# Rescheduling the second gate projection and the gathered-row fetches inside the dense value phase

A Trainium2 kernel in Tile, reviewed for correctness before it was run.

## The reference

~~~python
import math
import jax
import jax.numpy as jnp
from jax import lax
import numpy as np
D_MODEL = 2048
BATCH = 1
SEQ = 512
DEPTH = 1
D_SSM = D_MODEL // 2
D_ATT = D_MODEL - D_SSM
SSM_HEADDIM = 64
SSM_HEADS = D_SSM // SSM_HEADDIM
SSM_GROUPS = 2
SSM_HPG = SSM_HEADS // SSM_GROUPS
SSM_STATE = 128
CONV_WIDTH = 4
CHUNK = 128
D_CONV = D_SSM + 2 * SSM_GROUPS * SSM_STATE
ATT_HEADDIM = 64
ATT_HEADS = D_ATT // ATT_HEADDIM
ATT_KV_HEADS = 2
ATT_QPK = ATT_HEADS // ATT_KV_HEADS
WINDOW = 128
D_KV = ATT_KV_HEADS * ATT_HEADDIM
PEER_HEADS = 8
PEER_KEYS = 128
PEER_EXPERTS = PEER_KEYS * PEER_KEYS
PEER_TOPK = 16
PEER_QDIM = 256
PEER_HALF = PEER_QDIM // 2
PEER_TOKEN_BLOCK = 128
N_MOD = 6
ALPHA = (2.0 * DEPTH) ** 0.25
BETA = (8.0 * DEPTH) ** -0.25
EPS = 1e-5
SPLIT_IDX = (D_SSM,
             D_SSM + D_CONV,
             D_SSM + D_CONV + SSM_HEADS,
             D_SSM + D_CONV + SSM_HEADS + D_ATT,
             D_SSM + D_CONV + SSM_HEADS + D_ATT + D_KV)
D_IN = SPLIT_IDX[-1] + D_KV
kernel_name = "hybrid_ssd_swa_peer_deepnorm_adaln"
def layer_norm(x, g, b):
    xf = x.astype(jnp.float32)
    mu = jnp.mean(xf, axis=-1, keepdims=True)
    var = jnp.mean(jnp.square(xf - mu), axis=-1, keepdims=True)
    return ((xf - mu) * lax.rsqrt(var + EPS) * g.astype(jnp.float32) + b.astype(jnp.float32)).astype(x.dtype)
def rms_norm(x, g):
    xf = x.astype(jnp.float32)
    return xf * lax.rsqrt(jnp.mean(jnp.square(xf), axis=-1, keepdims=True) + EPS) * g.astype(jnp.float32)
def causal_dwconv(x, w, b):
    out = lax.conv_general_dilated(
        x, w[:, None, :].astype(x.dtype), window_strides=(1,), padding=[(CONV_WIDTH - 1, 0)],
        dimension_numbers=('NWC', 'WIO', 'NWC'), feature_group_count=x.shape[-1])
    return out + b.astype(x.dtype)
def ssd_chunked(xh, dt, A, Bm, Cm):
    b, s = xh.shape[:2]
    nc = s // CHUNK
    xh = xh.reshape(b, nc, CHUNK, SSM_GROUPS, SSM_HPG, SSM_HEADDIM)
    dt = dt.reshape(b, nc, CHUNK, SSM_GROUPS, SSM_HPG)
    Bm = Bm.reshape(b, nc, CHUNK, SSM_GROUPS, SSM_STATE)
    Cm = Cm.reshape(b, nc, CHUNK, SSM_GROUPS, SSM_STATE)
    a_cum = jnp.cumsum(dt * A, axis=2)
    a_t = jnp.moveaxis(a_cum, 2, -1)
    seg = a_t[..., :, None] - a_t[..., None, :]
    causal = jnp.tril(jnp.ones((CHUNK, CHUNK), dtype=bool))
    decay = jnp.exp(jnp.where(causal, seg, -jnp.inf))
    cb = jnp.einsum('bclgn,bcsgn->bcgls', Cm, Bm)
    w = cb[:, :, :, None] * decay * jnp.moveaxis(dt, 2, -1)[..., None, :]
    y_diag = jnp.einsum('bcgrls,bcsgrp->bclgrp', w, xh)
    decay_to_end = jnp.exp(a_cum[:, :, -1:] - a_cum)
    states = jnp.einsum('bclgn,bclgr,bclgrp->bcgrpn', Bm, decay_to_end * dt, xh)
    chunk_decay = jnp.exp(a_cum[:, :, -1])
    def step(h, inp):
        st, dec = inp
        return dec[..., None, None] * h + st, h
    h0 = jnp.zeros((b, SSM_GROUPS, SSM_HPG, SSM_HEADDIM, SSM_STATE), jnp.float32)
    _, prev = lax.scan(step, h0, (jnp.moveaxis(states, 1, 0), jnp.moveaxis(chunk_decay, 1, 0)))
    prev = jnp.moveaxis(prev, 0, 1)
    y_off = jnp.einsum('bclgn,bcgrpn,bclgr->bclgrp', Cm, prev, jnp.exp(a_cum))
    return (y_diag + y_off).reshape(b, s, SSM_GROUPS, SSM_HPG, SSM_HEADDIM)
def sliding_window_sink_attention(q, k, v, sinks):
    f32 = jnp.float32
    b, s, _ = q.shape
    nb = s // WINDOW
    qh = q.astype(f32).reshape(b, nb, WINDOW, ATT_KV_HEADS, ATT_QPK, ATT_HEADDIM) * (ATT_HEADDIM ** -0.5)
    kh = k.astype(f32).reshape(b, nb, WINDOW, ATT_KV_HEADS, ATT_HEADDIM)
    vh = v.astype(f32).reshape(b, nb, WINDOW, ATT_KV_HEADS, ATT_HEADDIM)
    def with_prev(t):
        prev = jnp.concatenate([jnp.zeros_like(t[:, :1]), t[:, :-1]], axis=1)
        return jnp.concatenate([prev, t], axis=2)
    kb, vb = with_prev(kh), with_prev(vh)
    scores = jnp.einsum('bnqhrd,bnshd->bnhrqs', qh, kb)
    qi = jnp.arange(WINDOW)[:, None]
    kj = jnp.arange(2 * WINDOW)[None, :]
    dist = qi + WINDOW - kj
    band = (dist >= 0) & (dist < WINDOW)
    block_ids = jnp.arange(nb)[:, None, None]
    mask = band[None] & ((block_ids > 0) | (kj >= WINDOW)[None])
    scores = jnp.where(mask[None, :, None, None], scores, -jnp.inf)
    sink = sinks.astype(f32).reshape(ATT_KV_HEADS, ATT_QPK)[None, None, :, :, None, None]
    m = jnp.maximum(jnp.max(scores, axis=-1, keepdims=True), sink)
    p = jnp.exp(scores - m)
    denom = jnp.sum(p, axis=-1, keepdims=True) + jnp.exp(sink - m)
    o = jnp.einsum('bnhrqs,bnshd->bnqhrd', p / denom, vb)
    return o.reshape(b, s, D_ATT)
def hybrid_mixer(h, w_in, conv_w, conv_b, dt_bias, a_log, d_skip, ssm_norm_g, sinks, att_norm_g, w_out):
    f32 = jnp.float32
    b, s, _ = h.shape
    proj = h @ w_in
    z, xbc, dt_raw, q, k, v = jnp.split(proj, list(SPLIT_IDX), axis=-1)
    xbc = jax.nn.silu(causal_dwconv(xbc, conv_w, conv_b))
    xs, Bm, Cm = jnp.split(xbc, [D_SSM, D_SSM + SSM_GROUPS * SSM_STATE], axis=-1)
    dt = jax.nn.softplus(dt_raw.astype(f32) + dt_bias.astype(f32))
    A = -jnp.exp(a_log.astype(f32))
    xh = xs.astype(f32).reshape(b, s, SSM_GROUPS, SSM_HPG, SSM_HEADDIM)
    y = ssd_chunked(xh, dt.reshape(b, s, SSM_GROUPS, SSM_HPG), A.reshape(SSM_GROUPS, SSM_HPG),
                    Bm.astype(f32).reshape(b, s, SSM_GROUPS, SSM_STATE),
                    Cm.astype(f32).reshape(b, s, SSM_GROUPS, SSM_STATE))
    y = y + d_skip.astype(f32).reshape(SSM_GROUPS, SSM_HPG)[..., None] * xh
    y_ssd = rms_norm(y.reshape(b, s, D_SSM) * jax.nn.silu(z.astype(f32)), ssm_norm_g)
    y_att = rms_norm(sliding_window_sink_attention(q, k, v, sinks), att_norm_g)
    return jnp.concatenate([y_ssd, y_att], axis=-1).astype(h.dtype) @ w_out
def peer(h, w_q, sub_keys, u_tab, v_tab):
    f32 = jnp.float32
    b, s, d = h.shape
    blocks = h.reshape(-1, PEER_TOKEN_BLOCK, d)
    keys = sub_keys.astype(f32)
    def block(hb):
        t = hb.shape[0]
        q = (hb @ w_q).astype(f32).reshape(t, PEER_HEADS, 2, PEER_HALF)
        sc = jnp.einsum('thcd,hcnd->thcn', q, keys)
        val, idx = lax.top_k(sc, PEER_TOPK)
        cand = val[..., 0, :, None] + val[..., 1, None, :]
        cand_idx = idx[..., 0, :, None] * PEER_KEYS + idx[..., 1, None, :]
        best, pos = lax.top_k(cand.reshape(t, PEER_HEADS, PEER_TOPK * PEER_TOPK), PEER_TOPK)
        expert = jnp.take_along_axis(cand_idx.reshape(t, PEER_HEADS, PEER_TOPK * PEER_TOPK), pos, axis=-1)
        g = jax.nn.softmax(best, axis=-1)
        u = u_tab[expert]
        a = jnp.einsum('td,thkd->thk', hb, u)
        wgt = (g * jax.nn.gelu(a.astype(f32), approximate=False)).astype(hb.dtype)
        return jnp.einsum('thk,thkd->td', wgt, v_tab[expert])
    return lax.map(block, blocks).reshape(b, s, d)
def setup_inputs(seed: int = 0) -> dict:
    key = jax.random.key(seed)
    ks = jax.random.split(key, 24)
    f32 = jnp.float32
    L = DEPTH
    def nrm(k, shape, scale):
        return jax.random.normal(k, shape, f32) * scale
    x = nrm(ks[0], (BATCH, SEQ, D_MODEL), 1.0)
    c = nrm(ks[1], (BATCH, D_MODEL), 1.0)
    w_ada = nrm(ks[2], (L, D_MODEL, N_MOD * D_MODEL), 0.5 * D_MODEL ** -0.5)
    b_ada = nrm(ks[3], (L, N_MOD * D_MODEL), 0.01)
    w_in = nrm(ks[4], (L, D_MODEL, D_IN), D_MODEL ** -0.5)
    w_in = w_in.at[:, :, SPLIT_IDX[-1]:].multiply(BETA)
    conv_w = nrm(ks[5], (L, CONV_WIDTH, D_CONV), CONV_WIDTH ** -0.5)
    conv_b = nrm(ks[6], (L, D_CONV), 0.02)
    dt0 = jnp.exp(jax.random.uniform(ks[7], (L, SSM_HEADS), f32, math.log(1e-3), math.log(1e-1)))
    dt_bias = dt0 + jnp.log(-jnp.expm1(-dt0))
    a_log = jnp.log(jax.random.uniform(ks[8], (L, SSM_HEADS), f32, 1.0, 16.0))
    d_skip = 1.0 + nrm(ks[9], (L, SSM_HEADS), 0.02)
    ssm_norm_g = 1.0 + nrm(ks[10], (L, D_SSM), 0.02)
    attn_sinks = nrm(ks[11], (L, ATT_HEADS), 0.5)
    attn_norm_g = 1.0 + nrm(ks[12], (L, D_ATT), 0.02)
    w_out = nrm(ks[13], (L, D_SSM + D_ATT, D_MODEL), BETA * (D_SSM + D_ATT) ** -0.5)
    ln1_g = 1.0 + nrm(ks[14], (L, D_MODEL), 0.02)
    ln1_b = nrm(ks[15], (L, D_MODEL), 0.02)
    peer_w_q = nrm(ks[16], (L, D_MODEL, PEER_HEADS * PEER_QDIM), D_MODEL ** -0.5)
    peer_sub_keys = nrm(ks[17], (L, PEER_HEADS, 2, PEER_KEYS, PEER_HALF), PEER_HALF ** -0.5)
    peer_u = nrm(ks[18], (L, PEER_EXPERTS, D_MODEL), D_MODEL ** -0.5)
    peer_v = nrm(ks[19], (L, PEER_EXPERTS, D_MODEL), BETA)
    ln2_g = 1.0 + nrm(ks[20], (L, D_MODEL), 0.02)
    ln2_b = nrm(ks[21], (L, D_MODEL), 0.02)
    return {'x': x, 'c': c, 'w_ada': w_ada, 'b_ada': b_ada, 'w_in': w_in, 'conv_w': conv_w,
            'conv_b': conv_b, 'dt_bias': dt_bias, 'a_log': a_log, 'd_skip': d_skip,
            'ssm_norm_g': ssm_norm_g, 'attn_sinks': attn_sinks, 'attn_norm_g': attn_norm_g,
            'w_out': w_out, 'ln1_g': ln1_g, 'ln1_b': ln1_b, 'peer_w_q': peer_w_q,
            'peer_sub_keys': peer_sub_keys, 'peer_u': peer_u, 'peer_v': peer_v,
            'ln2_g': ln2_g, 'ln2_b': ln2_b}
def reference(x, c, w_ada, b_ada, w_in, conv_w, conv_b, dt_bias, a_log, d_skip, ssm_norm_g,
              attn_sinks, attn_norm_g, w_out, ln1_g, ln1_b, peer_w_q, peer_sub_keys, peer_u,
              peer_v, ln2_g, ln2_b):
    for l in range(DEPTH):
        mod = jax.nn.silu(c) @ w_ada[l] + b_ada[l]
        shift1, scale1, gate1, shift2, scale2, gate2 = [m[:, None, :] for m in jnp.split(mod, N_MOD, axis=-1)]
        h = x * (1.0 + scale1) + shift1
        y = hybrid_mixer(h, w_in[l], conv_w[l], conv_b[l], dt_bias[l], a_log[l], d_skip[l],
                         ssm_norm_g[l], attn_sinks[l], attn_norm_g[l], w_out[l])
        x = layer_norm(ALPHA * x + gate1 * y, ln1_g[l], ln1_b[l])
        h = x * (1.0 + scale2) + shift2
        y = peer(h, peer_w_q[l], peer_sub_keys[l], peer_u[l], peer_v[l])
        x = layer_norm(ALPHA * x + gate2 * y, ln2_g[l], ln2_b[l])
    return x
_first_inputs = setup_inputs
def setup_inputs(seed=0):
    import zlib
    import numpy as np
    out = dict(_first_inputs(seed))
    spreads = {}
    factors = {'b_ada': 4.423,
     'conv_b': 8.0,
     'd_skip': 8.0,
     'ssm_norm_g': 8.0,
     'attn_sinks': 8.0,
     'attn_norm_g': 8.0,
     'ln2_g': 2.875,
     'ln2_b': 2.765}
    for name, (base, spread) in spreads.items():
        noise = np.random.default_rng([zlib.crc32(name.encode()), seed]).standard_normal(out[name].shape)
        drawn = base * np.exp(spread * noise) if base else spread * noise
        out[name] = jnp.asarray(drawn.astype(out[name].dtype))
    for name, factor in factors.items():
        out[name] = (out[name] * factor).astype(out[name].dtype)
    return out
_narrow_inputs = setup_inputs
def setup_inputs(seed=0):
    out = dict(_narrow_inputs(seed))
    wider = {'d_skip': 4.18, 'ssm_norm_g': 4.71, 'attn_norm_g': 4.5, 'ln2_g': 3.23, 'ln2_b': 3.24}
    for name, times in wider.items():
        mean = out[name].mean()
        out[name] = (mean + times * (out[name] - mean)).astype(out[name].dtype)
    return out
_drawn_inputs = setup_inputs
def setup_inputs(seed=0):
    import zlib
    import numpy as np
    out = dict(_drawn_inputs(seed))
    spreads = {}
    factors = {}
    for name, (base, spread) in spreads.items():
        noise = np.random.default_rng([zlib.crc32(name.encode()), seed]).standard_normal(out[name].shape)
        drawn = base * np.exp(spread * noise) if base else spread * noise
        out[name] = jnp.asarray(drawn.astype(out[name].dtype))
    for name, factor in factors.items():
        out[name] = (out[name] * factor).astype(out[name].dtype)
    return out
~~~

## The kernel before

This version passed the check below.

Parts that the change does not touch are left out, as marked.

~~~python
import math
from contextlib import ExitStack, nullcontext
import numpy as np
import concourse.bass as bass
import concourse.tile as tile
from concourse import mybir
from concourse.masks import make_identity
F32 = mybir.dt.float32
F32R = mybir.dt.float32r
F16 = mybir.dt.float16
I32 = mybir.dt.int32
U32 = mybir.dt.uint32
AF = mybir.ActivationFunctionType
ALU = mybir.AluOpType
AX = mybir.AxisListType
PSUM = bass.MemoryType.PSUM
P = 128
S = 512
D = 2048
NK = D // P
NB = S // P
H = 16
ALPHA = 2.0 ** 0.25
EPS = 1e-5
NEG = -1.0e30
LOW = -3.0e38
WAVE = ((0, 4), (4, 4), (8, 4), (12, 2), (14, 2))
SHARE = (4, 4, 8, 8)
RATE_X = 2
RATE_Z = 2.5
RATE_S = 0.6
EARLY_Q = 6
TAIL = ((0, 1, 2), (0, 1), ())
G_SCALE = 32768.0
REST = 6
GB = 1
T0 = GB * P
ND = NB - GB
NT = S - T0
X = 32
XG = P // X
NU = NT - X
LENS = [16 // (r + 1) for r in range(8)]
NC = sum(LENS) + 8
U0 = 9
U1 = 112
C_C = 0
C_BADA = 16
C_CW = C_BADA + 64
C_CB = C_CW + 48
C_D = C_CB + 12
C_GS = C_D + 8
C_GA = C_GS + 8
C_L1G = C_GA + 8
C_L1B = C_L1G + 16
NCOL = C_L1B + 16
# ... lines 57 to 75 left out
class Tags:
    def __init__(self, pool, default=2, **bufs):
        self.pool, self.default, self.bufs, self.alias = pool, default, bufs, {}
    def tile(self, shape, dt, name, tag):
        tag = self.alias.get(tag, tag)
        return self.pool.tile(shape, dt, name=name, tag=tag, bufs=self.bufs.get(tag, self.default))
class Ring:
# ... lines 83 to 86 left out
    def tile(self, shape, dt, name, tag):
# ... lines 88 to 90 left out
        return pool.tile(shape, dt, name=name, tag=slot, bufs=1)
def body(ctx, tc, I, out, dbg=None):
    nc = tc.nc
    V, A, G, T = nc.vector, nc.scalar, nc.gpsimd, nc.tensor
    def dump(name, ap):
        if dbg is not None and name in dbg:
            nc.sync.dma_start(dbg[name], ap)
    ps = Ring()
    psp = ctx.enter_context(tc.tile_pool(name="psp", bufs=1, space=PSUM))
# ... lines 100 to 104 left out
    const = ctx.enter_context(tc.tile_pool(name="const", bufs=1))
    hp = ctx.enter_context(tc.tile_pool(name="hp", bufs=1))
    stp = ctx.enter_context(tc.tile_pool(name="stp", bufs=1))
    st = Ring()
    front = ExitStack()
    rawp = front.enter_context(tc.tile_pool(name="rawp", bufs=1))
# ... lines 111 to 114 left out
    cols = const.tile([P, NCOL], F32, name="cols")
    nc.sync.dma_start(cols, I["cols"])
    smallr = const.tile([P, 48], F32, name="smallr")
    nc.scalar.dma_start(smallr, I["small"].to_broadcast([P, 48]))
    ident = const.tile([P, P], F32, name="ident")
    make_identity(nc, ident)
    ones = const.tile([P, P], F32, name="ones")
    G.memset(ones, 1.0)
    triu = const.tile([P, P], F32, name="triu")
    G.affine_select(triu, ones, pattern=[[1, P]], compare_op=ALU.is_ge, fill=0.0, base=0, channel_multiplier=-1)
    iota = const.tile([P, P], F32, name="iota")
    G.iota(iota, pattern=[[1, P]], base=0, channel_multiplier=0, allow_small_or_imprecise_dtypes=True)
    iota16 = const.tile([P, P], F16, name="iota16")
    V.tensor_copy(iota16, iota)
    shift1 = const.tile([P, 16], F32, name="shift1")
    scale1 = const.tile([P, 16], F32, name="scale1")
    shift2 = const.tile([P, 16], F32, name="shift2")
    scale2 = const.tile([P, 16], F32, name="scale2")
    cs = const.tile([P, 16], F32, name="cs")
# ... lines 134 to 145 left out
    ct_ = const.tile([P, 16], F32, name="ct_")
    ch = const.tile([P, 16], F32, name="ch")
# ... lines 148 to 150 left out
    def split(st, raw, shape, tag, gain=None):
        hi = st.tile(shape, F32R, name="hi", tag=tag + "hi")
        lo = st.tile(shape, F32R, name="lo", tag=tag + "lo")
# ... lines 154 to 165 left out
    def rsq(pool, v, n, scale, tag):
        b = pool.tile([P, n], F32, name="rb", tag=tag + "b")
        t = pool.tile([P, n], F32, name="rt", tag=tag + "t")
        w = pool.tile([P, n], F32, name="rw", tag=tag + "w")
# ... lines 170 to 177 left out
    def ada(st, ps, ac, m, slot, dst, plus=None, pieces=((0, 1024), (1024, 1024)), n=1, tag="rawa"):
        for c0, w in pieces:
            acc = ac.tile([P, w], F32, name="acc", tag="ada")
            for k0 in range(0, 16, n):
                raw = st.tile([P, n, w], F32, name="wa", tag=tag)
                nc.sync.dma_start(raw, I["w_ada"][k0 * P:(k0 + n) * P, m * D + c0:m * D + c0 + w].rearrange(
                    "(k p) c -> p k c", p=P))
                for kt in range(k0, k0 + n):
                    with tc.issue_after(pace[0]):
                        if kt == 0:
                            V.tensor_scalar(acc, raw[:, 0, :], cs[:, 0:1], None, ALU.mult)
                        else:
                            V.scalar_tensor_tensor(acc, raw[:, kt - k0, :], cs[:, kt:kt + 1], acc, ALU.mult, ALU.add)
                    if n == 1 or kt % 2:
                        yield
            if plus is not None:
                pc = ps.tile([P, 512], F32, name="pc", tag="pc")
# ... lines 195 to 200 left out
            for j in range(w // 512):
                osl = slice(c0 + j * 512, c0 + (j + 1) * 512)
                row = ac.tile([1, 512], F32, name="grow", tag="pre")
                with tc.issue_after(pace[0]):
                    nc.scalar.dma_start(row, I["bg"][slot:slot + 1, osl])
                pc = ps.tile([P, 512], F32, name="pc", tag="pc")
                T.matmul(pc[0:1, :], ones[:, 0:1], acc[:, j * 512:(j + 1) * 512], start=True, stop=True)
                V.tensor_tensor(row, pc[0:1, :], row, ALU.add)
                nc.scalar.dma_start(dst[:, osl], row)
    def run(gen):
        for _ in gen:
            pass
    pace = [None]
    def pump(gen, n):
        for _ in range(n):
            if next(gen, gen) is gen:
                return
    with ExitStack() as sa:
        mx = sa.enter_context(tc.tile_pool(name="mx", bufs=1))
        rt = Tags(sa.enter_context(tc.tile_pool(name="rt", bufs=2)), bT=1, cT=1, xdt=1, btok=1, cbm=1, hst=1, sc=1, sq=2, ada=1)
        win = I["w_in"]
        hhi = hp.tile([P, NK, S], F32R, name="hhi", tag="ahi")
        hlo = hp.tile([P, NK, S], F32R, name="hlo", tag="alo")
        turn = [0]
        def early(m, slot, dst, plus, d0, n):
            w, c0, step = n * P, d0 * P, 16 // n
            mv = SHARE[d0 // 4]
            acc = rt.tile([P, w], F32, name="acc", tag="ada")
            pc = ps.tile([P, 512], F32, name="pc", tag="pc")
            for k0 in range(0, NK, step):
                pool, tag = ((rt, "xdt"), (rt, "sc"), (mx, "ya0"), (mx, "ya1"))[turn[0] % 4]
                turn[0] += 1
                raw = pool.tile([P, step, w], F32, name="wa", tag=tag)
# ... lines 234 to 244 left out
            row = rt.tile([1, w], F32, name="erow", tag="pre")
# ... lines 246 to 254 left out
        def modulate(d0, n):
            for k in range(d0, d0 + n):
                xr = rt.tile([P, S], F32, name="xr", tag="t0")
# ... lines 258 to 260 left out
        def partgemm(src, ps_tile, k0, n, tag="raw"):
            raw = st.tile([P, n, P], F32, name="wi", tag=tag)
# ... lines 263 to 268 left out
        def colgemm(src, ps_tile, rate):
            for half in range(2):
                partgemm(src, ps_tile, half * 8, 8)
                due[0] += rate
                pump(rest, int(due[0]))
                due[0] -= int(due[0])
        def modrest():
# ... lines 276 to 280 left out
        yssd = mx.tile([P, 8, S], F32, name="yssd")
        hcw = mx.tile([P, 60], F32, name="hcw")
        V.tensor_scalar(hcw, cols[:, C_CW:C_CW + 60], 0.5, None, ALU.mult)
        def conv_silu(ci, pst, dst):
            pre = rt.tile([P, S + 3], F32, name="pre", tag="pre")
            G.memset(pre[:, 0:3], 0.0)
            A.copy(pre[:, 3:], pst)
            u = rt.tile([P, S], F32, name="cu", tag="t0")
# ... lines 289 to 291 left out
            th = rt.tile([P, S], F32, name="th", tag="t1")
# ... lines 293 to 295 left out
        def group_tiles(g):
            gt_["bT"] = rt.tile([P, S], F32, name="bT", tag="bT")
            gt_["cT"] = rt.tile([P, S], F32, name="cT", tag="cT")
            return [gt_["bT"], gt_["cT"]] + [yssd[:, g * 4 + j, :] for j in range(4)]
        dsts = group_tiles(0)
        kT = mx.tile([P, P + S], F32, name="kT")
        G.memset(kT[:, :P], 0.0)
        pieces = WAVE
        run(ada1(*pieces[0]))
        modulate(*pieces[0])
        wave = [ps.tile([P, 512], F32, name=f"pw{i}", tag=("acc", "acc", "s", "s", "po", "m", "m")[i]) for i in range(7)]
        for q, (d0, n) in enumerate(pieces):
            end = q + 1 == len(pieces)
            ahead = iter(()) if end else ada1(*pieces[q + 1])
            for i in range(7):
                partgemm(win[i if i < 6 else 12], wave[i], d0, n, ("raw", "rawa")[i % 2])
                pump(ahead, 1)
                if end and i < 6:
                    conv_silu(i, wave[i], dsts[i])
                elif end:
                    A.copy(kT[:, P:], wave[i])
            if not end:
                run(ahead)
                modulate(*pieces[q + 1])
        vtok = mx.tile([P, NB, P], F32, name="vtok")
        dt = mx.tile([P, NB, H], F32, name="dt")
        pv = [ps.tile([P, 512], F32, name=f"pv{b}", tag="ssmm"[b]) for b in range(NB)]
        for qd in range(4):
            raw = st.tile([P, 4, 256], F32, name="wv", tag="raw")
# ... lines 325 to 334 left out
        sp = [mx.tile([P, NB, H], F32, name=f"sp{i}") for i in range(4)]
# ... lines 336 to 349 left out
        an = mx.tile([P, H], F32, name="an")
        A.activation(an, smallr[:, H:2 * H], AF.Exp)
        da = mx.tile([P, NB, H], F32, name="da")
        V.scalar_tensor_tensor(da, dt, -1.0, an[:, None, :].to_broadcast([P, NB, H]), ALU.mult, ALU.mult)
        acol = mx.tile([P, NB, H], F32, name="acol")
        dte = mx.tile([P, NB, H], F32, name="dte")
        cd = mx.tile([P, NB, H], F32, name="cd")
        daf = da.rearrange("p c h -> p (c h)")
        pc = ps.tile([P, 512], F32, name="pc", tag="m")
# ... lines 359 to 365 left out
        pr = ps.tile([P, 512], F32, name="pr", tag="m")
        for b in range(NB):
            T.matmul(pr[:H, b * P:(b + 1) * P], da[:, b, :], triu, start=True, stop=True)
        asplit = mx.tile([P, S], F32R, name="asplit")
        pick = mx.tile([P, H], F32R, name="pick")
# ... lines 371 to 375 left out
        def ssd_tokens(i):
            g = ssd["g"]
            src = ssd["bT"] if i == 0 else yssd[:, g * 4 + i - 2, :]
            pt = ps.tile([P, 512], F32, name="pt", tag="m")
            for b in range(NB):
                T.transpose(pt[:, b * P:(b + 1) * P], src[:, b * P:(b + 1) * P], ident)
            if i == 0:
                btok, cbm = ssd["btok"], ssd["cbm"]
                V.tensor_copy(btok.rearrange("p c n -> p (c n)"), pt)
                pcb = ps.tile([P, 512], F32, name="pcb", tag="m")
# ... lines 386 to 396 left out
        def ssd_begin(g, bT, cT):
            ssd.update(g=g, bT=bT, cT=cT)
            ssd["xdt"] = rt.tile([P, NB, S], F32, name="xdt", tag="xdt")
            ssd["btok"] = rt.tile([P, NB, P], F32, name="btok", tag="btok")
            ssd["cbm"] = rt.tile([P, NB, P], F32, name="cbm", tag="cbm")
            ssd["hst"] = rt.tile([P, 3, S], F32, name="hst", tag="hst")
        def ssd_states():
            g, xdt, hst = ssd["g"], ssd["xdt"], ssd["hst"]
            for b in range(NB - 1):
                xd = rt.tile([P, S], F32, name="xd", tag="t0")
                V.tensor_tensor(xd.rearrange("p (r q) -> p r q", q=64), xdt[:, b, :].rearrange("p (r q) -> p r q", q=64),
                                dte[:, b, g * 8:g * 8 + 8].unsqueeze(2).to_broadcast([P, 8, 64]), ALU.mult)
                pst = ps.tile([P, 512], F32, name="pst", tag="m")
# ... lines 410 to 412 left out
                else:
                    hm = rt.tile([P, S], F32, name="hm", tag="t1")
# ... lines 415 to 418 left out
        def ssd_heads(j):
            g, xdt, hst, cbm, cT = ssd["g"], ssd["xdt"], ssd["hst"], ssd["cbm"], ssd["cT"]
            py = ps.tile([P, 512], F32, name="py", tag="po")
            for r in range(2):
                h = g * 8 + j * 2 + r
                pa = ps.tile([P, 512], F32, name="par", tag="s")
                T.matmul(pa, pick[:48, h:h + 1].to_broadcast([48, P]), asplit[:48, :], start=True, stop=True)
                e = rt.tile([P, S], F32, name="e", tag="e")
# ... lines 427 to 430 left out
                ct = rt.tile([P, 3 * P], F32, name="ct", tag="ct")
# ... lines 432 to 446 left out
        for n, i in enumerate((2, 3, 4, 5, 0, 1)):
            if n == 4:
                dsts = group_tiles(1)
            pa = ps.tile([P, 512], F32, name="pa", tag="acc")
# ... lines 451 to 454 left out
        ya = [mx.tile([P, 4, S], F32, name=f"ya{i}", tag=f"ya{i}") for i in range(2)]
        yatt = [ya[i // 4][:, i % 4, :] for i in range(8)]
        mask = mx.tile([P, 2, 256], F32, name="mask")
# ... lines 458 to 462 left out
        rsum = mx.tile([P, 8], F32, name="rsum")
        sums = {0: [], 4: []}
        def square_sum(c, y):
            n = len(sums[c])
            sq = mx.tile([P, S], F32, name="sqa", tag=f"sqa{c}") if n == 0 else rt.tile([P, S], F32, name="sq", tag="sq")
# ... lines 468 to 471 left out
            if n == 7:
                pc = ps.tile([P, 512], F32, name="pq", tag="m")
# ... lines 474 to 479 left out
        def scores(i):
            pa = ps.tile([P, 512], F32, name="pa", tag="acc")
            colgemm(win[13 + i], pa, RATE_Z)
            q = rt.tile([P, S], F32, name="q", tag="t1")
            A.copy(q, pa)
            sc = rt.tile([P, NB, 2, 256], F32, name="sc", tag="xdt" if i % 2 else "sc")
            for b0 in (0, 2):
                pS = [ps.tile([P, 512], F32, name=f"pS{r}", tag="s") for r in range(2)]
# ... lines 488 to 496 left out
            mm = rt.tile([P, NB, 2], F32, name="mm", tag="mm")
# ... lines 498 to 500 left out
            es = rt.tile([P, NB, 2], F32, name="es", tag="es")
# ... lines 502 to 504 left out
            sm = rt.tile([P, NB, 2], F32, name="sm", tag="sm")
# ... lines 506 to 512 left out
        def values(i):
            sc, sm = probs.pop(i)
            po = ps.tile([P, 512], F32, name="po", tag="po")
            for b in range(NB):
                pp = ps.tile([P, 512], F32, name="pp", tag="m")
                for r in range(2):
                    V.tensor_scalar(sc[:, b, r, :], sc[:, b, r, :], sm[:, b, r:r + 1], None, ALU.mult)
                    for kb in range(2):
                        if b == 0 and kb == 0:
                            continue
                        T.transpose(pp[:, (r * 2 + kb) * P:(r * 2 + kb + 1) * P], sc[:, b, r, kb * P:(kb + 1) * P], ident)
                pT = rt.tile([P, 4, P], F32, name="pT", tag="e")
# ... lines 525 to 537 left out
        def gate(i):
            pa = ps.tile([P, 512], F32, name="pa", tag="acc")
            colgemm(win[21 + i], pa, RATE_Z)
            zh = rt.tile([P, S], F32, name="zh", tag="t0")
            th = rt.tile([P, S], F32, name="zt", tag="t1")
# ... lines 543 to 563 left out
        gate(7)
        run(rest)
        rms = const.tile([P, 8], F32, name="rms")
        V.tensor_copy(rms, rsq(rt, rsum, 8, 1.0 / 1024, "q"))
# ... lines 568 to 575 left out
    def colgemm2(src, ps_tile, c0, c1=S, whole=True):
        if whole:
            both = st.tile([P, NK, P], F32, name="wu", tag="raw8")
            nc.sync.dma_start(both, src)
        for half in range(2):
            if whole:
                raw = both[:, half * 8:half * 8 + 8, :]
            else:
                raw = st.tile([P, 8, P], F32, name="wu", tag="raw")
# ... lines 585 to 592 left out
    with ExitStack() as sb:
        xb = sb.enter_context(tc.tile_pool(name="xb", bufs=1))
        rt = Tags(sb.enter_context(tc.tile_pool(name="rtB", bufs=2)), t1=5, ada=1)
        g1 = xb.tile([P, D], F32, name="g1")
        xres = xb.tile([P, NB, D], F32, name="xres")
        stats = xb.tile([P, NB, 4, 6], F32, name="stats")
        mv = xb.tile([P, NB, 2], F32, name="mv")
        st.slots["rawa"] = [(xb, "ra0"), (xb, "ra1")]
        gc = xb.tile([P, 16], F32, name="gc")
        bc = xb.tile([P, 16], F32, name="bc")
        hx = xb.tile([X, D], F32, name="hx")
        hf = xb.tile([P, D], F32, name="hf")
        shifting = ada(st, ps, rt, 3, 2, shift2, 0.0, ((1024, 1024),))
        def queries(hc):
            if hc % 2 == 0:
                early_q.append(ps.tile([P, 512], F32, name="pq", tag="acc"))
            at = hc % 2 * 2 * P
            colgemm2(I["w_q"][hc], early_q[-1][:, at:at + 2 * P], 0, 2 * P, False)
        def norm1(b):
# ... lines 612 to 614 left out
            for q in range(4):
                xq = xres[:, b, q * 512:(q + 1) * 512]
                V.tensor_scalar(xq, xq, mv[:, b, 0:1], rs[:, 0:1], ALU.subtract, ALU.mult)
                pt = ps.tile([P, 512], F32, name="pt", tag="m")
                for k in range(4):
                    T.transpose(pt[:, k * P:(k + 1) * P], xres[:, b, (q * 4 + k) * P:(q * 4 + k + 1) * P], ident)
                hT = rt.tile([P, 4, P], F32, name="hT", tag="hT")
# ... lines 622 to 632 left out
                if b < GB:
                    pb = ps.tile([P, 512], F32, name="pb", tag="m")
# ... lines 635 to 637 left out
                if b == NB - 1:
                    pb = ps.tile([P, 512], F32, name="pb", tag="m")
# ... lines 640 to 647 left out
        for tbs, dc in [(t, d) for t in ((0, 1), (2, 3)) for d in range(4)]:
            dsl = slice(dc * 512, (dc + 1) * 512)
            t1 = {}
            for half in (1, 0):
                pa = {b: ps.tile([P, 512], F32, name=f"po{b}", tag="acc") for b in tbs}
                for q in range(4):
                    raw = st.tile([P, 2, 512], F32, name="wo", tag="raw")
                    nc.sync.dma_start(raw, I["w_out"][dc, half * 2 + q // 2][:, q % 2 * 2:q % 2 * 2 + 2, :])
                    hi, lo, ins = split(st, raw, [P, 2, 512], "w")
                    pace[0] = ins.ins
                    for b in tbs:
                        sl = slice(b * P, (b + 1) * P)
                        for k in range(2):
                            kk = (1 - half) * 8 + q * 2 + k
                            mm3(pa[b], hhi[:, kk, sl], hlo[:, kk, sl], hi[:, k, :], lo[:, k, :],
                                q == 0 and k == 0, q == 3 and k == 1)
                    if dc or tbs[0]:
                        due[0] += RATE_S
                        pump(shifting, int(due[0]))
                        due[0] -= int(due[0])
                if tbs[0] and dc == 3 and half == 0:
                    for hc in range(EARLY_Q):
                        queries(hc)
# ... lines 671 to 675 left out
                for b in tbs:
                    if half == 1:
                        t1[b] = rt.tile([P, 512], F32, name="t1", tag="t1")
# ... lines 679 to 682 left out
                    V.scalar_tensor_tensor(xres[:, b, dsl], xres[:, b, dsl], ALPHA, t1[b], ALU.mult, ALU.add)
                    V.bn_stats(stats[:, b, dc, :], xres[:, b, dsl])
                    if dc == 3 and b >= 2:
                        norm1(b)
            if tbs[0] and dc == 0:
                run(shifting)
                V.tensor_tensor(gc, cols[:, C_L1G:C_L1G + 16], scale2, ALU.mult)
                V.tensor_tensor(bc, cols[:, C_L1B:C_L1B + 16], scale2, ALU.mult)
                V.tensor_tensor(bc, bc, shift2, ALU.add)
                norm1(0)
            if tbs[0] and dc == 1:
                norm1(1)
    front.close()
    stq = ctx.enter_context(tc.tile_pool(name="stq", bufs=1))
# ... lines 697 to 699 left out
    keep = ctx.enter_context(tc.tile_pool(name="keep", bufs=1))
    h2t = keep.tile([P, D], F32, name="h2t")
    exi = keep.tile([P, P], I32, name="exi")
    adot = keep.tile([P, P], F32, name="adot")
    gw0 = keep.tile([P, P], F32, name="gw0")
    exx = keep.tile([P, X], I32, name="exx")
    gwx = keep.tile([P, X], F32, name="gwx")
    adx = keep.tile([P, X], F32, name="adx")
    yg = Tags(ctx.enter_context(tc.tile_pool(name="yg", bufs=1)), row=3, gl=2)
    pending, count, gacc = [], [0], h2t
    ROWS = X + 2 * P
# ... lines 711 to 732 left out
    def spread_x():
        wx = rt.tile([X, P], F32, name="wx", tag="gf0")
        nc.gpsimd.dma_start(wx.rearrange("t (q r) -> t q r", q=XG), wxs.rearrange("q t r -> t q r"))
        m = rt.tile([X, 4], F32, name="mx", tag="gsm")
# ... lines 737 to 744 left out
    def fetch(pace, after, lag):
# ... lines 746 to 753 left out
        row = yg.tile([P, D], F32, name="row", tag="row")
# ... lines 755 to 760 left out
    with ExitStack() as sc_:
        sel = sc_.enter_context(tc.tile_pool(name="sel", bufs=1))
        rt = Tags(sc_.enter_context(tc.tile_pool(name="rtC", bufs=2)), best=1, pos=1, gsm=1, pf=1, eq=1, cand=1, s2=1, gq=1, oj=4,
                  qT=3, gb=1, tr0=1, tr1=1, tr2=1, gf0=1, gf1=1, gf2=1)
        rt.alias = {"ada": "gq", "pre": "qT", "oi": "qT", "keyT": "oj", "o1": "oj", "pu": "oj"}
        vals = sel.tile([P, NB, 16, 16], F32, name="vals")
        idx = sel.tile([P, NB, 16, 16], F32, name="idx")
        def top16(dv, di, src, n):
            s2 = rt.tile([P, P], F32, name="s2", tag="s2")
# ... lines 770 to 777 left out
        for n in range(2):
            r = yg.tile([P, D], F32, name="lrow", tag="row")
            nc.gpsimd.dma_start(r, I["rows"][n:n + 1, :].to_broadcast([P, D]))
            lrow.append(r)
        for b in range(NB):
            xr = yg.tile([P, D], F32, name="xr", tag="row")
# ... lines 784 to 787 left out
        for hc in range(16):
            pa = ps.tile([P, 512], F32, name="pa", tag="acc")
            c0 = 2 * P if hc < EARLY_Q else 0
            colgemm2(I["w_q"][hc], pa[:, c0:], c0)
            keyT = rt.tile([P, P], F32, name="keyT", tag="keyT")
            nc.scalar.dma_start(keyT, I["keysT"][:, hc, :])
            qT = rt.tile([P, S], F32, name="qT", tag="qT")
# ... lines 795 to 797 left out
            pS = ps.tile([P, 512], F32, name="pS", tag="m")
            iu = rt.tile([P, NB, 16], U32, name="iu", tag="iu")
# ... lines 800 to 806 left out
        gw = sel.tile([P, NB, P], F32, name="gw")
        isel = sel.tile([P, NB, P], F32, name="isel")
        jsel = sel.tile([P, NB, P], F32, name="jsel")
# ... lines 810 to 821 left out
        def second_topk(b):
            vv = vals[:, b, :, :].rearrange("p (h c) k -> p h c k", c=2)
            ii = idx[:, b, :, :].rearrange("p (h c) k -> p h c k", c=2)
            best = rt.tile([P, 8, 16], F32, name="best", tag="best")
            pos = rt.tile([P, 8, 16], U32, name="pos", tag="pos")
            cand = rt.tile([P, 8, NC], F32, name="cand", tag="cand")
# ... lines 828 to 831 left out
            code = rt.tile([P, 8, NC], F32, name="code", tag="cand")
            pairs(code, ii, float(P))
            pf = rt.tile([P, 8, 16], F32, name="pf", tag="pf")
            V.tensor_copy(pf, pos)
            yield
            for h in range(8):
                eq = rt.tile([P, 16, NC], F32, name="eq", tag="eq")
# ... lines 839 to 843 left out
            ex = exi if b < GB else rt.tile([P, P], I32, name="ex", tag="pu")
            V.tensor_copy(ex, jsel[:, b, :])
            if b >= GB:
                pu = rt.tile([P, P], I32, name="pu", tag="pu")
                V.tensor_scalar(pu, ex, 7, None, ALU.logical_shift_right)
                V.tensor_copy(isel[:, b, :], pu)
                pu = rt.tile([P, P], I32, name="pu", tag="pu")
# ... lines 851 to 855 left out
            sm = rt.tile([P, 8], F32, name="gsm", tag="gsm")
# ... lines 857 to 864 left out
        def build_g(b):
            tr = []
            for n, src in enumerate((isel, jsel, gw)):
                pt = ps.tile([P, 512], F32, name="ptg", tag="m")
                T.transpose(pt[:, :P], src[:, b, :], ident)
                t = rt.tile([P, P], F32, name=f"tr{n}", tag=f"tr{n}")
# ... lines 871 to 875 left out
            g16 = rt.tile([P, P], F16, name="g16", tag="gb")
            ghi = rt.tile([P, P], F32, name="ghi", tag="gf0")
# ... lines 878 to 882 left out
            def onehots(k):
                oj = rt.tile([P, 2, P], F16, name="oj", tag="oj")
                oi = rt.tile([P, 2, 2, P], F16, name="oi", tag="oi")
# ... lines 886 to 897 left out
            def keep_g(k, pg):
                t4 = k // 2
                if t4 % 8 == 0:
                    gq[0] = rt.tile([P, P, 32], F32, name="gq", tag="gq")
                A.activation(gq[0][:, :, t4 % 8 * 4:t4 % 8 * 4 + 4], pg.rearrange("p (t i) -> p i t", t=4), AF.Copy,
                             scale=1.0 / G_SCALE)
                if t4 % 8 == 7:
                    nc.scalar.dma_start(gds[(b - GB) * 4 + t4 // 8].rearrange("j g x -> j (g x)"),
                                        gq[0].rearrange("p i t -> p (i t)"))
            hot, pgs = {}, {}
            for k in range(64 + 2):
                if k < 64:
                    hot[k] = onehots(k)
                if 0 <= k - 1 < 64:
                    if (k - 1) % 2 == 0:
                        pg = ps.tile([P, 512], F32, name="pg", tag="m")
                    gather(k - 1, *hot.pop(k - 1), pg)
                    pgs[k - 1] = pg
                if k >= 2 and (k - 2) % 2 == 1:
                    keep_g(k - 2, pgs.pop(k - 2))
                yield
                if k % 16 == 1 and 16 < k < 64:
                    for _ in range(REST):
                        yield
        def dense_u(i):
            pa = ps.tile([P, 512], F32, name="pa", tag="acc")
            hl = colgemm2(I["uT"][i], pa[:, :NU], T0, T0 + NU)
            gl = yg.tile([P, NU], F32, name="gl", tag="gl")
            A.activation(gl, pa[:, :NU], AF.Gelu)
            nc.scalar.dma_start(gas[i], gl)
            return hl
        choose = [second_topk(b) for b in range(NB)]
        build = [build_g(b) for b in range(GB, NB)]
        plan = make_plan()
        for i in range(U1):
            hl = dense_u(i)
            for kind, b, n in plan[i]:
                pump(choose[b] if kind == "c" else build[b - GB], n)
            if i >= U0:
                for _ in range(1 + (i % 3 == 2)):
                    fetch(hl[1].bitcast(F32)[:, 0, 0:1], hl[2].ins, 1)
        for gen in choose + build:
            run(gen)
    with ExitStack() as sv:
        rt = Tags(sv.enter_context(tc.tile_pool(name="rtD", bufs=2)), ada=1, pre=1)
        wv = sv.enter_context(tc.tile_pool(name="wv", bufs=1))
        wp3 = wv.tile([P, 2, 4, NT], F32R, name="wp3")
        fst = wv.tile([P, NB, 4, 6], F32, name="fst")
        fmv = wv.tile([P, NB, 2], F32, name="fmv")
        slots = [wp3]
        top = wv.tile([P, X], F32, name="top")
        nc.gpsimd.dma_start(top, mxs.to_broadcast([P, X]))
        held = {}
        def bring(gi, after):
            with tc.issue_after(after):
                bring_(gi)
        def bring_(gi):
            w = rt.tile([P, 4, NT], F32, name="w", tag="w")
            A.copy(w[:, :, NU:], top[:, None, :].to_broadcast([P, 4, X]))
            nc.scalar.dma_start(w[:, :, :NU], gas[gi * 4:gi * 4 + 4].rearrange("i j t -> j i t"))
            gt = rt.tile([P, NT // 32, 4, 32], F32, name="gt", tag="gt")
            nc.scalar.dma_start(gt.rearrange("p q i t -> p q (i t)"), gds[:, :, gi, :].rearrange("q j x -> j q x"))
            held[gi] = w, gt
        def weights(gi):
            w, gt = held.pop(gi)
            wr = w.rearrange("p i (q t) -> p q i t", t=32)
            V.tensor_tensor(wr, wr, gt, ALU.mult)
            wp = slots[gi % 3]
            split_into(wp[:, 0], wp[:, 1], w)
            return wp
        def finish(b, y, spread):
            V.bn_aggr(fmv[:, b, :], fst[:, b, :, :])
            q = rsq(rt, fmv[:, b, 1:2], 1, 1.0, "f")
            if spread:
                nm = rt.tile([P, 1], F32, name="nm", tag="nm")
                V.scalar_tensor_tensor(nm, fmv[:, b, 0:1], -1.0, q[:, 0:1], ALU.mult, ALU.mult)
            for hf in range(4):
                sl = slice(hf * 512, (hf + 1) * 512)
                if hf in spread:
                    A.activation(y[:, sl], y[:, sl], AF.Identity, scale=q[:, 0:1], bias=nm[:, 0:1])
                    G.tensor_tensor(y[:, sl], y[:, sl], l2g[:, sl], ALU.mult)
                    G.tensor_tensor(y[:, sl], y[:, sl], l2b[:, sl], ALU.add)
                else:
                    V.scalar_tensor_tensor(y[:, sl], y[:, sl], fmv[:, b, 0:1], l2g[:, sl], ALU.subtract, ALU.mult)
                    V.scalar_tensor_tensor(y[:, sl], y[:, sl], q[:, 0:1], l2b[:, sl], ALU.mult, ALU.add)
                eng = nc.sync if hf % 2 else nc.scalar
                eng.dma_start(out[b * P:(b + 1) * P, sl], y[:, sl])
        def big(src):
            r = yg.tile([P, D], F32, name="big", tag="row")
            nc.scalar.dma_start(r, src)
            return r
        ws = {}
        for i in range(U1, P):
            hl = dense_u(i)
            for _ in range(1 + (i % 3 == 2)):
                fetch(hl[1].bitcast(F32)[:, 0, 0:1], hl[2].ins, 1)
            if i == P - 8:
                bring(0, hl[2].ins)
            if i == P - 6:
                bring(1, hl[2].ins)
            if i == P - 4:
                ws[0] = weights(0)
            if i == P - 2:
                bring(2, hl[2].ins)
        yacc = hp.tile([P, NB, D], F32, name="yacc", tag="ahi")
        l2g = yacc[:, ND, :]
        wpr = hp.tile([P, 2, 2, 4, NT], F32R, name="wpr", tag="alo")
        slots += [wpr[:, 0], wpr[:, 1]]
        nc.scalar.dma_start(l2g, I["rows"][2:3, :].to_broadcast([P, D]))
        ws[1] = weights(1)
        bring(3, hl[2].ins)
        g2 = None
        gate2 = ada(st, ps, rt, 5, 1, g2s, pieces=tuple((c0, 512) for c0 in range(0, D, 512)), n=4, tag="raw8")
        for sg in range(16):
            last = sg == 15
            for dc in range(4):
                dsl = slice(dc * 512, (dc + 1) * 512)
                pa = [ps.tile([P, 512], F32, name=f"pv{b}", tag="acc") for b in range(ND)]
                final = last and dc == 3
                hls = []
                for part in range(2):
                    gi = sg * 2 + part
                    hl = []
                    both = st.tile([P, 4, 512], F32, name="wvv", tag="raw8")
                    nc.sync.dma_start(both, I["vT"][gi, dc])
                    for n in range(2):
                        raw = both[:, 2 * n:2 * n + 2, :]
                        if final and part + n == 2:
                            hi = rt.tile([P, 2, 512], F32R, name="hi", tag="w")
                            lo = rt.tile([P, 2, 512], F32R, name="lo", tag="gt")
                            hl.append((hi, lo, split_into(hi, lo, raw)))
                        else:
                            hl.append(split(st, raw, [P, 2, 512], "w"))
                    hls += hl
                    if final:
                        continue
                    for b in range(ND):
                        sl = slice(b * P, (b + 1) * P)
                        for i in range(4):
                            hi, lo = hl[i // 2][:2]
                            mm3(pa[b], ws[gi][:, 0, i, sl], ws[gi][:, 1, i, sl], hi[:, i % 2, :], lo[:, i % 2, :],
                                part == 0 and i == 0, part == 1 and i == 3)
                    if sg < 15 and (dc, part) in ((1, 1), (3, 1)) and sg * 2 + 4 + dc // 2 < 32:
                        bring(sg * 2 + 4 + dc // 2, hl[1][2].ins)
                    if not last and (dc, part) in ((1, 0), (3, 0)):
                        nx = sg * 2 + 2 + dc // 2
                        ws[nx] = weights(nx)
                    if sg > 1 and part == 0:
                        pace[0] = hl[1][2].ins
                        pump(gate2, 1)
                    if sg < 14:
                        for n in range(1 + (part + dc == 4 or (sg % 4, dc, part) == (0, 1, 0))):
                            fetch(hl[n][1].bitcast(F32)[:, 0, 0:1], hl[1][2].ins, 1)
                done = [None]
                for b in range(ND):
                    if final:
                        sl = slice(b * P, (b + 1) * P)
                        for i in range(8):
                            w, (hi, lo) = ws[sg * 2 + i // 4], hls[i // 2][:2]
                            with tc.issue_after(done[0]) if done[0] else nullcontext():
                                ins = mm3(pa[b], w[:, 0, i % 4, sl], w[:, 1, i % 4, sl], hi[:, i % 2, :], lo[:, i % 2, :],
                                          i == 0, i == 7)
                        done[0] = ins.ins
                    ya = yacc[:, b, dsl]
                    if sg == 0:
                        A.copy(ya, pa[b])
                        continue
                    if last:
                        t = rt.tile([P, 512], F32, name="tl", tag="lrow")
                        V.tensor_tensor(t, pa[b], g2[:, dsl], ALU.mult)
                        V.tensor_tensor(ya, ya, t, ALU.add)
                        V.bn_stats(fst[:, GB + b, dc, :], ya)
                        if dc == 3:
                            finish(GB + b, yacc[:, b, :], TAIL[b])
                        continue
                    V.tensor_tensor(ya, ya, pa[b], ALU.add)
                    if sg == 14:
                        r = rt.tile([P, 512], F32, name="rs", tag="lrow")
                        with tc.issue_after(hls[0][2].ins):
                            nc.scalar.dma_start(r, resid[GB + b, :, dsl])
                        V.tensor_tensor(ya, ya, g2[:, dsl], ALU.mult)
                        V.scalar_tensor_tensor(ya, r, ALPHA, ya, ALU.mult, ALU.add)
            if sg == 13:
                while pending or count[0] < ROWS:
                    fetch(hl[1][1].bitcast(F32)[:, 0, 0:1], hl[1][2].ins, 1)
                g2 = big(g2s[0:1, :].to_broadcast([P, D]))
                l2b = big(I["rows"][3:4, :].to_broadcast([P, D]))
                r = big(resid[0])
                for dc in range(4):
                    dsl = slice(dc * 512, (dc + 1) * 512)
                    V.tensor_tensor(gacc[:, dsl], gacc[:, dsl], g2[:, dsl], ALU.mult)
                    V.scalar_tensor_tensor(gacc[:, dsl], r[:, dsl], ALPHA, gacc[:, dsl], ALU.mult, ALU.add)
                    V.bn_stats(fst[:, 0, dc, :], gacc[:, dsl])
                finish(0, gacc, ())
def host(inputs):
    f = lambda n: np.asarray(inputs[n])
    x = f("x")[0]
    cs = np.ascontiguousarray
    colv = lambda v: v.reshape(-1, P).T
    w = f("w_in")[0]
    z, xbc, dtw, q, k, v = np.split(w, [1024, 2560, 2576, 3600, 3728], axis=1)
    perm = np.concatenate([np.r_[i * 64:(i + 1) * 64, (8 + i) * 64:(9 + i) * 64] for i in range(8)])
    order = []
    for g in range(2):
        order += [np.arange(1024 + g * 128, 1152 + g * 128), np.arange(1280 + g * 128, 1408 + g * 128)]
        order += [np.arange((g * 4 + j) * 128, (g * 4 + j + 1) * 128) for j in range(4)]
    xo = np.concatenate(order)
    wi = np.concatenate([xbc[:, xo], k, q[:, perm], z], axis=1)
    wi = wi.reshape(NK, P, 29, P).transpose(2, 1, 0, 3)
    wvdt = np.concatenate([v, dtw, np.zeros((D, 112), w.dtype)], axis=1).reshape(NK, P, 256).transpose(1, 0, 2)
    ba = f("b_ada")[0].reshape(6, D)
    cw = f("conv_w")[0][:, xo].reshape(4, 12, P).transpose(2, 1, 0).reshape(P, 48)
    cols = np.concatenate([
        colv(f("c")[0]), colv(ba[0]), colv(ba[1]), colv(ba[3]), colv(ba[4]), cw, colv(f("conv_b")[0][xo]),
        colv(np.repeat(f("d_skip")[0], 64)), colv(f("ssm_norm_g")[0]), colv(f("attn_norm_g")[0][perm]),
        colv(f("ln1_g")[0]), colv(f("ln1_b")[0])], axis=1)
    sinks = f("attn_sinks")[0].reshape(2, 8).T.reshape(-1)
    wo = f("w_out")[0]
    wo = np.concatenate([wo[:1024], wo[1024:][perm]], axis=0)
    wo = wo.reshape(4, 4, P, 4, 512).transpose(3, 0, 2, 1, 4)
    u, vt = f("peer_u")[0], f("peer_v")[0]
    a = {
        "x": x,
        "xT": x.T.reshape(NK, P, S).transpose(1, 0, 2),
        "cols": cols,
        "small": np.concatenate([f("dt_bias")[0], f("a_log")[0], sinks])[None, :],
        "w_ada": f("w_ada")[0],
        "bg": np.stack([ba[2], ba[5]]),
        "w_in": wi,
        "w_vdt": wvdt,
        "w_out": wo,
        "rows": np.stack([f("ln1_g")[0], f("ln1_b")[0], f("ln2_g")[0], f("ln2_b")[0]]),
        "w_q": f("peer_w_q")[0].reshape(NK, P, 16, P).transpose(2, 1, 0, 3),
        "keysT": f("peer_sub_keys")[0].reshape(16, P, P).transpose(2, 0, 1),
        "uT": u.reshape(P, P, NK, P).transpose(0, 3, 2, 1),
        "vT": vt.reshape(32, 4, P, 4, 512).transpose(0, 3, 2, 1, 4),
    }
    if GB:
        a["u"] = u
        a["v"] = vt
    return {n: cs(t) for n, t in a.items()}
def kernel(**inputs):
    import concourse.bacc as bacc
    from concourse.bass_utils import run_bass_kernel_spmd
    nc = bacc.Bacc("TRN2", target_bir_lowering=False, num_devices=1)
    arrays = host(inputs)
    aps = {n: nc.dram_tensor(n, t.shape, mybir.dt.from_np(t.dtype), kind="ExternalInput").ap()
           for n, t in arrays.items()}
    out = nc.dram_tensor("out", (S, D), F32, kind="ExternalOutput").ap()
    with tile.TileContext(nc, schedule_with_timeline_sim=True) as tc:
        with ExitStack() as ctx:
            body(ctx, tc, aps, out)
    r = run_bass_kernel_spmd(nc, [arrays], core_ids=[0])
    return r.results[0]["out"].reshape(1, S, D)
~~~

## The change

The change finishes the gathered rows one super-group earlier by issuing ten fetches in every `sg` instead of nine or ten. The second adaLN gate (`gate2`) no longer trickles through super-groups 2 and up. It runs in `sg` 12 and 13, two steps after every part, so that its weight loads do not compete with the row gathers of the earlier super-groups. A `run(gate2)` ahead of the load of `g2` completes whatever the pumps leave.

~~~diff
--- before.py
+++ after.py
@@ -1041,13 +1041,13 @@
                         bring(sg * 2 + 4 + dc // 2, hl[1][2].ins)
                     if not last and (dc, part) in ((1, 0), (3, 0)):
                         nx = sg * 2 + 2 + dc // 2
                         ws[nx] = weights(nx)
-                    if sg > 1 and part == 0:
+                    if sg > 11:
                         pace[0] = hl[1][2].ins
-                        pump(gate2, 1)
+                        pump(gate2, 2)
                     if sg < 14:
-                        for n in range(1 + (part + dc == 4 or (sg % 4, dc, part) == (0, 1, 0))):
+                        for n in range(1 + (part + dc == 4 or (dc, part) == (1, 0))):
                             fetch(hl[n][1].bitcast(F32)[:, 0, 0:1], hl[1][2].ins, 1)
                 done = [None]
                 for b in range(ND):
                     if final:
@@ -1079,8 +1079,9 @@
                         V.scalar_tensor_tensor(ya, r, ALPHA, ya, ALU.mult, ALU.add)
             if sg == 13:
                 while pending or count[0] < ROWS:
                     fetch(hl[1][1].bitcast(F32)[:, 0, 0:1], hl[1][2].ins, 1)
+                run(gate2)
                 g2 = big(g2s[0:1, :].to_broadcast([P, D]))
                 l2b = big(I["rows"][3:4, :].to_broadcast([P, D]))
                 r = big(resid[0])
                 for dc in range(4):
~~~

## The check

The check is the build for the chip, then a run in the instruction-level simulator with its race detector on. The run must end, and the outputs must be finite and agree with the reference within bounds. The ways it can end:

A. it passes
B. a data race: two accesses to the same memory (SBUF, PSUM or DRAM) that nothing orders, a PSUM bank conflict among them
C. a semaphore race: a wait that different increments can meet, or an increment or clear that is not ordered with a wait and can change what the wait sees
D. deadlock or hang: instructions wait on each other for ever, whether the build finds the cycle, the simulator stops, or the run times out
E. NaN or inf turns up in an output or on the way
F. wrong values: finite, but they differ from the reference by more than the check allows
G. a read of memory that was never written or still holds another tile's data, or an access out of bounds
H. the build refuses the kernel: no space, an operand or instruction that the hardware rules do not allow, or a check of the builder such as low-precision accumulation
I. the chip stops the program with an error

## The review, before the run

**Does `gate2` finish before `g2s` is read?** The generator runs four pieces of width 512 with `n=4`. `if n == 1 or kt % 2: yield` gives 8 yields per piece, 32 in all.
- The new pumps give 4 `dc` x 2 `part` x 2 = 16 steps in each of `sg` 12 and 13, so 32.
- That stops at the last yield, before the fourth piece's column sum and its store to `g2s`. Without `run(gate2)` the last 512 columns would be missing.
- `run(gate2)` precedes `g2 = big(g2s[0:1, :].to_broadcast([P, D]))`. The RAW through `g2s` is the same tracked dependency as before, only closer in time.
- In `sg` 14 and 15 the generator is exhausted, and `if next(gen, gen) is gen: return` makes the pump harmless.

**The `raw8` ring.** `both` and the gate's `raw` share it, and both are 8 KiB per partition.
- Previously a gate tile stayed live from one `dc` to the next, while two more `both` tiles were allocated.
- Now one pump of two allocates a tile and uses all four `kt` slices before returning, so lifetimes are shorter.
- The vector operations carry `issue_after(pace[0])`, and `pace[0]` is the current part's split, already emitted. Every edge points backward in program order, so the ring cannot close a cycle. Only the load rate rises.

**PSUM tag `pc`.** The reductions come at steps 9, 17 and 25: `sg` 12 `dc` 2 `part` 0, `sg` 13 `dc` 0 `part` 0, and `sg` 13 `dc` 2 `part` 0. The last falls after `sg` 13's evacuations. The old code also allocated `pc` at `part == 0`, with three `pa` accumulations open. No new bank pattern appears, and Tile orders same-bank accesses of two engines within a tile.

**`acc` (`ada`, one buffer) and `row` (`pre`, one buffer).** Each piece reads its `acc` in the matmul before the next piece overwrites it. `row` is loaded, added to and stored before reuse. Order and arithmetic are unchanged, so numerics are too.

**Fetch counts.** `ROWS` = 32 + 256 = 288.
- The `dense_u` loops issue 119 + 39 = 158.
- The old value phase issued 14 x 9 + 4 = 130, exactly reaching 288 at the end of `sg` 13.
- The new one issues 10 per `sg`, reaching 288 at the end of `sg` 12. Ten calls in `sg` 13 then find `count[0] == ROWS`.
- The first drains the lagging entries. The remaining nine meet an empty `pending` with `count[0] == ROWS`, which the old schedule never produced.

This is the place that deserves the least trust, because the head of `fetch` is not shown. The loop `while pending or count[0] < ROWS` ends in the passing version, so `fetch` must be able to drain without issuing a row at 288. `row = yg.tile(...)` sits at function level, so an early return before it is very likely. An index past `exi` is therefore closed off. What remains open is an unguarded `pending.pop(0)` on an empty list, which would stop the build with a Python error. A drain condition that tests `pending` is the natural form.

**Fetch operands.** At `(dc, part) == (1, 0)`, `n` takes 0 and 1, and `hl` holds two splits by then. The same double call already ran at (3, 1) of every `sg` and at (1, 0) of every fourth. The switch from u rows to v rows at row 160 falls in `sg` 0, whose schedule is identical.

**`yg` row slots.** There are three. Pending rows are drained before the three `big` tiles `g2`, `l2b` and `r` are written.

**DMA ordering.** The Trainium skill's "DMA: Bandwidth & Descriptors" says only a completion semaphore orders a dependent transfer, not a shared queue. The `g2s` store and load still rely on Tile's wait, and no manual semaphore was added.

**Space.** No new tag or larger shape appears.

Chances: A 87%, B 1%, C 1%, D 3%, E 0.5%, F 1.5%, G 1%, H 4.5%, I 0.5%.

Forecast: A

## The result

The version passed the check.

## An earlier try

An earlier version of this change produced NaN or inf:

~~~text
NonfiniteError: g2s_95 has 65536 nan elements, 25%
~~~

From that version to this one:

~~~diff
--- before.py
+++ after.py
@@ -1074,18 +1074,19 @@
                     if sg == 14:
                         r = rt.tile([P, 512], F32, name="rs", tag="lrow")
                         with tc.issue_after(hls[0][2].ins):
                             nc.scalar.dma_start(r, resid[GB + b, :, dsl])
                         V.tensor_tensor(ya, ya, g2[:, dsl], ALU.mult)
                         V.scalar_tensor_tensor(ya, r, ALPHA, ya, ALU.mult, ALU.add)
             if sg == 13:
                 while pending or count[0] < ROWS:
                     fetch(hl[1][1].bitcast(F32)[:, 0, 0:1], hl[1][2].ins, 1)
+                run(gate2)
                 g2 = big(g2s[0:1, :].to_broadcast([P, D]))
                 l2b = big(I["rows"][3:4, :].to_broadcast([P, D]))
                 r = big(resid[0])
                 for dc in range(4):
                     dsl = slice(dc * 512, (dc + 1) * 512)
                     V.tensor_tensor(gacc[:, dsl], gacc[:, dsl], g2[:, dsl], ALU.mult)
                     V.scalar_tensor_tensor(gacc[:, dsl], r[:, dsl], ALPHA, gacc[:, dsl], ALU.mult, ALU.add)
                     V.bn_stats(fst[:, 0, dc, :], gacc[:, dsl])
                 finish(0, gacc, ())
~~~

## Which parts matter

Each of these was run through the same check:

- the change without its part at lines 1045 to 1049 (from `if sg > 1 and part == 0:`) of the kernel before: passed the check
- the change without its part at lines 1083 to 1083 (from `g2 = big(g2s[0:1, :].to_broadcast([P, D]))`) of the kernel before: produced NaN or inf ("NonfiniteError: g2s_95 has 65536 nan elements, 25%")

## Why

**The step count decides it.** `gate2` is built with four pieces of 512 columns and `n=4`. In `ada`, `if n == 1 or kt % 2: yield` gives 8 yields per piece, so 32 in all.

The last yield of a piece comes after `kt` = 15. The matmul with `ones`, the addition of the bias row and the store `nc.scalar.dma_start(dst[:, osl], row)` all come after it. The tail of piece p therefore runs on step 8p + 1: steps 9, 17, 25 and 33.

The new guard `if sg > 11:` with `pump(gate2, 2)` gives 4 `dc` x 2 `part` x 2 = 16 steps in `sg` 12 and 16 in `sg` 13. The total is 32, one short of 33. The old guard gave 4 steps in each of `sg` 2 to 13, 48 in all. Step 33 then fell in `sg` 10 at `dc` 0, long before `g2` was loaded.

**What closes the gap.** `run(gate2)` stands directly above `g2 = big(g2s[0:1, :].to_broadcast([P, D]))`. It takes step 33 and emits the fourth store before the load. Tile then sees a write followed by a read of `g2s` and orders them.

**What the runs show.** The earlier try lacked only that line, and leaving the line out of this version gives the same message: `g2s_95 has 65536 nan elements, 25%`. The broadcast read covers 128 x 2048 = 262144 elements. One piece over 128 partitions is 128 x 512 = 65536, exactly a quarter.

In that form the store was still emitted, by the first pump of `sg` 14. In code order that is after the load, so the dependency ran the wrong way: the store followed the read. The simulator fills unwritten memory with NaN, so the read showed up.

With the old pump and fetch lines kept and `run(gate2)` added, the check passes. The generator is already exhausted there, so the call does nothing.

**Later pumps.** In `sg` 14 and 15 the guard still holds, but `if next(gen, gen) is gen:` returns at once. Setting `pace[0]` there reaches no instruction, since the generator that reads it has ended.

**Slots.** The gate tile in `raw8` is 4 x 512 x 4 bytes = 8 KiB per partition, the same as `both`. Two steps use one gate tile completely, and the steps pair up evenly inside each part. A gate tile is no longer live across a later allocation of `both`. `acc` and `row` are used in the same order as before.

**Fetches.** Taking one row per call, the `dense_u` loops make 158 calls. The old value phase made 14 x 9 + 4 = 130, which reaches `ROWS` = 288 at the end of `sg` 13. The new one makes 10 per `sg` and reaches 288 at the end of `sg` 12. The ten calls in `sg` 13 then have no new row to issue. The pass shows that `fetch` tolerates this; how it does so lies in lines left out.

**Not settled.** The run without lines 1045 to 1049 removed the pump edit and the fetch edit together, so neither was tried alone. A `run(gate2)` placed after the load of `g2` was not run; by code order it would leave the same quarter unwritten at the read. The check measures no speed, so the gain from the new schedule is not shown.

## On a chip

The Trainium skill's "DMA: Bandwidth & Descriptors" says that only a completion semaphore orders a DMA that reads what an earlier DMA wrote, so on a chip the `g2s` store and load rest on the wait that Tile emits. No chip run is shown, and nothing shown gives the time of the denser gate loads in `sg` 12 and 13.

## The review in hindsight

The forecast was right. The deciding step was the count: 32 pumped steps stop "at the last yield, before the fourth piece's column sum and its store to `g2s`", followed by the remark that "without `run(gate2)` the last 512 columns would be missing". The run with that line left out confirms it to the element: 65536 of 262144.

The place named as least trusted, ten `fetch` calls in `sg` 13 with nothing left to issue, proved harmless. The count that led there was sound, taking one row per call. The body of `fetch` is left out, so a small chance for a build failure was fair.

One point was left unsaid. Without the added line, the pump in `sg` 14 would still emit the last store, only after the read in code order. The fault is therefore a late write and not a missing one.

## What to carry to other kernels

When work is spread by stepping a generator, count the steps against the yields plus one if code follows the last yield. Here 32 steps met 32 yields, and the final store stayed behind. Before the first reader of the result, drain the generator, as `run(gate2)` does. Tile orders accesses as the code emits them, so a write emitted after its reader is ordered behind that reader. When a NaN count is given, divide it by the piece size: a whole piece points to a write that came too late or not at all, and the code order tells which.
